# A change to a kernel

A Trainium2 kernel in raw Bass. Each change is traced through the code before it is run; then its result is given, and at the end why.

## The inputs

From the reference program:

~~~python
D_MODEL = 2048
BATCH = 1
SEQ = 256
DEPTH = 1
HEAD_DIM = 64
A_HEADS = 8
A_WIDTH = A_HEADS * HEAD_DIM
CHUNK = 128
B_WIDTH = 768
CONV_WIDTH = 3
DILATION_PATTERNS = ((128, 1), (512, 4), (2048, 16))
C_HEADS_PER_PATTERN = 4
C_HEADS = C_HEADS_PER_PATTERN * len(DILATION_PATTERNS)
C_WIDTH = C_HEADS * HEAD_DIM
D_MIX = A_WIDTH + B_WIDTH + C_WIDTH
PROJ_SIZES = (A_WIDTH, A_WIDTH, B_WIDTH, B_WIDTH, B_WIDTH, C_WIDTH, C_WIDTH, C_WIDTH)
PROJ_SPLITS = tuple(int(s) for s in np.cumsum(PROJ_SIZES)[:-1])
D_IN_PROJ = sum(PROJ_SIZES)
D_FF = 4 * D_MODEL
EPS = 1e-6
GRID_W = 64
MIX_W = D_MODEL
RWKV_W = MIX_W // 2
ATTN_W = MIX_W - RWKV_W
RWKV_HEADS = RWKV_W // HEAD_DIM
ATTN_Q_HEADS = ATTN_W // HEAD_DIM
ATTN_KV_HEADS = 4
KV_GROUPS = ATTN_Q_HEADS // ATTN_KV_HEADS
KV_W = ATTN_KV_HEADS * HEAD_DIM
DECAY_LORA = 96
AAA_LORA = 96
GATE_LORA = 256
GN_EPS = 64e-5
ROPE_THETA = 10000.0
ROPE_AXIS_DIM = HEAD_DIM // 2
Q_BLOCK = 128
NORM_EPS = 1e-6
PEER_HEADS = 8
def setup_inputs(seed=0):
    out = dict(first_inputs(seed))
    for name, value in second_inputs(seed + 1).items():
        if name != "x":
            out[name + "_2"] = value
    return out
def setup_inputs(seed=0):
    import zlib
    import numpy as np
    out = dict(_drawn_inputs(seed))
    spreads = {}
    factors = {'q_norm': 8.0,
     'k_norm': 8.0,
     'mlp_norm': 3.332,
     'w2_2': 6.513,
     'a0_2': 7.324,
     'lnx_w_2': 64.0,
     'lnx_b_2': 64.0,
     'q_norm_w_2': 23.938,
     'k_norm_w_2': 26.242,
     'norm1_w_2': 6.675,
     'norm2_w_2': 64.0,
     'normf_w_2': 7.742,
     'k_k_2': 3.886}
    for name, (base, spread) in spreads.items():
        noise = np.random.default_rng([zlib.crc32(name.encode()), seed]).standard_normal(out[name].shape)
        drawn = base * np.exp(spread * noise) if base else spread * noise
        out[name] = __import__('jax').numpy.asarray(drawn.astype(out[name].dtype))
    for name, factor in factors.items():
        out[name] = (out[name] * factor).astype(out[name].dtype)
    return out
~~~

## The kernel

This version passes the check below. Parts that the changes do not touch are left out, as marked.

~~~python
from contextlib import ExitStack
import numpy as np
import concourse.bass as bass
from concourse import mybir
from concourse.alu_op_type import AluOpType as ALU
F32 = mybir.dt.float32
BF16 = mybir.dt.bfloat16
U32 = mybir.dt.uint32
ACT = mybir.ActivationFunctionType
AX = mybir.AxisListType.X
P = 128
T = 256
D = 2048
KD = D // P
HD = 64
EPS = 1e-6
GN_EPS = 64e-5
# ... lines 18 to 23 stand in the diff
LOWEST = -3.0e38
STAGES = [("w_in", 44, 2), ("w_out", 16, 2), ("mlp_in", 64, 2), ("mlp_out", 16, 8),
          ("w_in2", 42, 2), ("w_out2", 16, 2), ("w_pq", 16, 2), ("u_tab", 128, 2), ("v_tab", 16, 16)]
UNIT0, BLOCK0 = {}, {}
_u = _b = 0
for _name, _n, _per in STAGES:
    UNIT0[_name] = _u
    BLOCK0[_name] = _b - 88
# ... lines 32 to 45 left out
def build(nc, A):
    V, S_, PE, G_ = nc.vector, nc.scalar, nc.tensor, nc.gpsimd
    with ExitStack() as ctx:
        def sb(name, words):
            return ctx.enter_context(nc.sbuf_tensor(name, [P, words], F32))
        def sem(name):
            return ctx.enter_context(nc.semaphore(name))
        wring = sb("wring", RING * BLK)
        sring = sb("sring", RING * BLK)
        xT = sb("xT", KD * T)
        hbuf = sb("hbuf", KD * T)
# ... lines 57 to 61 left out
        ps = ctx.enter_context(nc.psum_tensor("ps", [P, 8, 512], F32))
        wv = wring[:, :].rearrange("p (s k n) -> p s k n", s=RING, k=HALF)
        sv = sring[:, :].bitcast(BF16).rearrange("p (s v k n) -> p s v k n", s=RING, v=2, k=HALF)
        x3 = xT[:, :].rearrange("p (c t) -> p c t", t=T)
        hv = hbuf[:, :].bitcast(BF16).rearrange("p (v c t) -> p v c t", v=2, c=KD)
        h_hi, h_lo = hv[:, 0], hv[:, 1]
        ident, ones, blockones, iota = (cst[:, i * P:(i + 1) * P] for i in range(4))
        def words(base, n, inner=None, buf=arena):
            v = buf[:, base:base + n]
            return v if inner is None else v.rearrange("p (c t) -> p c t", t=inner)
# ... lines 72 to 123 left out
        cosT, sinT, perm = words(31264, 256), words(31520, 256), words(31776, 128)
        ksum = words(0, 2048, T, buf=hbuf)
        PCM = words(2048, 1024, P, buf=hbuf)
        SP_ = words(3072, 1024, P, buf=hbuf)
# ... lines 128 to 133 stand in the diff
        PR2 = words(10752, 32 * T, T)
        yA = words(18944, 2048, T)
        rtmp = words(26624, 512, T)
        qcos = words(10752, 10 * T, T)
        vtok2 = words(27136, 512, 256)
        PT2 = words(27648, 1024, 512)
        g_negm, g_den = words(2592, 32, buf=aux), words(2624, 32, buf=aux)
        gq8 = words(2656, 1, buf=aux)
# ... lines 142 to 158 left out
        ET = words(0, 768, T, buf=aux)
        OH = words(768, 2048, buf=aux).rearrange("p (s v t n) -> p s v t n", s=4, v=2, t=2)
        gl = words(1792, 512, T, buf=aux)
        gm = words(2304, 512, T, buf=aux)
# ... lines 163 to 170 stand in the diff
        freed = sem("psum_freed")
        dve = sem("dve_chain")
        sq_ready, ms_ready, m_ready, rt_ready = sem("sq_ready"), sem("ms_ready"), sem("m_ready"), sem("rt_ready")
        hf_ready, hhi_ready, h_ready = sem("hf_ready"), sem("hhi_ready"), sem("h_ready")
        tr_ready, tr_freed = sem("vtok_ready"), sem("vtok_copied")
        sq_heads = sem("sq_heads")
        hs_ready, hm_ready, hrt_ready, hr_ready = sem("headsum_ready"), sem("headmean_ready"), sem("headroot_ready"), sem("headrstd_ready")
        bc_ready, bc_used = sem("bcast_ready"), sem("bcast_used")
# ... lines 179 to 184 left out
        relu_done, hidhi_done, hid_done = sem("relu_done"), sem("hidhi_done"), sem("hid_done")
# ... lines 186 to 190 left out
        zl_ready, zl_used = sem("lora_sums_ready"), sem("lora_sums_used")
# ... lines 192 to 204 left out
        oh_ready, ohg_ready, raw_gated, raw_out, raw_hi, raw_done = sem("onehots_ready"), sem("onehots_gated"), sem("raw_gated"), sem("raw_out"), sem("raw_hi"), sem("raw_done")
        g_mm, g_out, gm_done = sem("gates_ready"), sem("gates_copied"), sem("gated")
# ... lines 207 to 215 left out
        def banks_before(site):
            return sum(BANKS[x] for x in SITES[:SITES.index(site)])
        def time_chunk(g):
            return g if g < 4 else 7 - g
        block = ctx.enter_context(nc.Block())
        def stage_done(name):
            return UNIT0[name] + UNITS[name]
        def for_units(e, name, make_part, take_out, first=0, stop=None):
            n, per = UNITS[name], PER[name]
            end = stop or n
            def pair(i, last):
                for r in range(2):
                    for j in range(per):
                        if not (last and per * r + RING + j >= 2 * per):
                            make_part(i, per * r + RING + j, (per * r + j) % RING)
                    take_out(2 * i + r, r)
            with e.Fori(first // 2, end // 2 - 1) as i:
                pair(i, False)
            pair(end // 2 - 1, end == n)
        def lo_part(e, E, name):
            b0, per = BLOCK0[name], PER[name]
            def make(i, k, slot):
                e.wait_ge(hi_done, 2 * per * i + (b0 + k + 1))
                E.tensor_tensor(sv[:, slot, 1], wv[:, slot], sv[:, slot, 0], ALU.subtract).then_inc(lo_done, 1)
# ... lines 240 to 252 stand in the diff
                for p in range(RING):
                    sp.wait_ge(f_mm, RING * i + (p - RING + 1))
                    load(w, RING * i + p, p)
            for name, units, per in STAGES[1:]:
                b0, w = BLOCK0[name], A[name]
                first = 0
                if name == "w_out":
                    first = 1
                    for s in range(RING):
                        sp.wait_ge(f_mm, FP32_BLOCKS - RING + s + 1)
                        load(w, s, s)
                with sp.Fori(first, units * per // RING) as i:
                    for p in range(RING):
                        sp.wait_ge(lo_done, RING * i + (b0 + p - RING + 1))
                        load(w, RING * i + p, p)
        @block.scalar
        def _(act):
            def hi_part(name):
                b0, per = BLOCK0[name], PER[name]
                def make(i, k, slot):
                    act.wait_ge(w_arrived[slot], (16 * 2 * per // RING) * i + 16 * (FP32_BLOCKS + b0 + k - slot) // RING + 16)
                    if b0 + k >= RING or not isinstance(i, int):
                        act.wait_ge(blk_mm, 2 * per * i + (b0 + k - RING + 1))
                    S_.activation(sv[:, slot, 0], wv[:, slot], ACT.Copy).then_inc(hi_done, 1)
                return make
            def ahead(name):
                for k in range(RING):
# ... lines 280 to 287 stand in the diff
                if n in (1, 2, 3):
                    for j in range(4):
                        act.wait_ge(hf_ready, 4 * n + j + 1)
                        S_.activation(h_hi[:, 4 * j:4 * j + 4], scr[:, 4 * j:4 * j + 4], ACT.Copy).then_inc(hhi_ready, 1)
            def split_hi(n, groups):
# ... lines 293 to 303 stand in the diff
                    act.wait_ge(f_mm, 4 * i + (2 * r + 2))
                    S_.activation(pT[:, 2 * i + r], ps[:, r, 0:T], ACT.Copy).then_inc(freed, 1)
            ahead("w_out")
            act.wait_ge(freed, 44)
            S_.activation(qk_sq, pT[:, 26:38], ACT.Square).then_inc(sq_heads, 1)
            for tt in range(2):
                act.wait_ge(tr_ready, tt + 1)
                S_.activation(vtok_a[:, tt], ps[:, 2 + tt, :], ACT.Copy).then_inc(tr_freed, 1)
            for tt in range(2):
                act.wait_ge(tr_ready, 3 + tt)
                S_.activation(vtok_c[:, tt, 0:512], ps[:, 4 + 2 * tt, :], ACT.Copy).then_inc(tr_freed, 1)
                S_.activation(vtok_c[:, tt, 512:768], ps[:, 5 + 2 * tt, 0:256], ACT.Copy).then_inc(tr_freed, 1)
# ... lines 316 to 328 left out
            for hd in range(12):
# ... lines 330 to 332 left out
                S_.activation(PTs[:, hd % 2], ps[:, 2 + hd % 2, 0:384], ACT.Copy).then_inc(pt_copied, 1)
# ... lines 334 to 337 left out
            def relu(u, r):
                act.wait_ge(blk_mm, 2 * u + (BLOCK0["mlp_in"] + 2))
                act.wait_ge(freed, u + (UNIT0["mlp_in"] - 1))
# ... lines 341 to 344 left out
            for_units(act, "mlp_out", hi_part("mlp_out"), lambda u, r: None)
            ahead("w_in2")
            norm(2)
            act.wait_ge(h_ready, 8)
            act.dma_start(tail, A["cst_rw"]).then_inc(mask2_in, 16)
            act.dma_start(lora, A["lora"][0]).then_inc(lora_in, 16)
            def scale_z(u, r):
                act.wait_ge(blk_mm, 2 * u + (BLOCK0["w_in2"] + 2))
                S_.activation(pT2[:, u], ps[:, r, 0:T], ACT.Copy, scale=c0[:, bass.ds(u, 1)]).then_inc(z_scaled, 1)
            S_.preload_act_table(ACT.Copy)
            for_units(act, "w_in2", hi_part("w_in2"), scale_z)
            ahead("w_out2")
            act.wait_ge(freed, stage_done("w_in2"))
            S_.activation(pT2[:, WL:WL + 2], pT2[:, WL:WL + 2], ACT.Tanh).then_inc(lin_ready, 1)
# ... lines 359 to 369 stand in the diff
                    act.wait_ge(yg_done, 4)
                    act.dma_start(lora, A["lora"][1]).then_inc(lora_in, 16)
                for c in range(8):
                    act.wait_ge(zl_ready, 8 * d + c // 2 + 1)
                    S_.activation(lw[:, c], ps[:, c // 2, (c % 2) * T:(c % 2 + 1) * T], ACT.Sigmoid, bias=col("w0", 8 * d + c)).then_inc(zl_used, 1)
# ... lines 375 to 380 stand in the diff
                S_.activation(lw, LL, ACT.Exp, scale=DECAY).then_inc(e_ready, 1)
                act.wait_ge(e_used, d + 1)
                S_.activation(EE, LL, ACT.Exp, scale=-DECAY)
                S_.activation(PC, PC, ACT.Exp, scale=-DECAY).then_inc(e_ready, 1)
                for g in range(4 * d, 4 * d + 4):
                    for n, what in enumerate(("v0", "bg1", "bg0", "v1")):
                        j = int(what[-1])
                        if what[0] == "v":
                            act.wait_ge(vt_ready, 2 * g + j + 1)
                            S_.activation(UV[64:128, 4 * j:4 * j + 4], ps[64:128, 6 + j, :].rearrange("p (c t) -> p c t", t=P), ACT.Copy).then_inc(vt_copied, 1)
                        else:
                            act.wait_ge(bt_ready, 2 * g + n)
                            S_.activation(BGt[:, 4 * j:4 * j + 4], ps[:, 4 + j, :].rearrange("p (c t) -> p c t", t=P), ACT.Copy).then_inc(bt_copied, 1)
                    for j in range(2):
                        act.wait_ge(n0_ready, 2 * g + j + 1)
                        S_.activation(Mc[:, 4 * j:4 * j + 4], ps[:, j, 0:T].rearrange("p (c t) -> p c t", t=HD), ACT.Copy).then_inc(n0_done, 1)
                    for l in range(5):
                        if l < 4:
                            for j in range(2):
                                act.wait_ge(m_mm, 8 * g + 2 * l + j + 1)
                                S_.activation(Mc[:, 4 * j:4 * j + 4], ps[:, 2 + j, 0:T].rearrange("p (c t) -> p c t", t=HD), ACT.Copy).then_inc(mc_done, 1)
                        for j in range(2):
                            act.wait_ge(mt_mm, 10 * g + 2 * l + j + 1)
                            S_.activation(MT[:, 4 * j:4 * j + 4], ps[:, 4 + j, :].rearrange("p (c t) -> p c t", t=P), ACT.Copy).then_inc(mt_done, 1)
                    for j in range(2):
                        act.wait_ge(r_ready, 2 * g + j + 1)
                        S_.activation(RS[:, 4 * j:4 * j + 4], ps[:, 6 + j, 0:T].rearrange("p (c t) -> p c t", t=HD), ACT.Copy, scale=-1.0).then_inc(rs_done, 1)
            act.wait_ge(yg_done, 8)
            act.wait_ge(bd_done, 8)
            act.dma_start(lora, A["gate_w"]).then_inc(lora_in, 16)
            act.dma_start(words(31264, 640), A["cst_rope"]).then_inc(rope_in, 16)
            S_.activation(sq2[:, 0:10], pT2[:, Q0:Q0 + 10], ACT.Square).then_inc(sq_heads, 1)
            root("gqa", 768)
            act.wait_ge(bc_used, banks_before("gqa"))
            S_.activation(sq2[:, 0:8], YS, ACT.Square).then_inc(sq_heads, 1)
# ... lines 416 to 425 left out
            for pc in range(8):
                for odd in range(2):
                    act.wait_ge(g_pt, 2 * pc + odd + 1)
                    S_.activation(PT2[:, odd], ps[:, odd, :], ACT.Copy).then_inc(g_ptc, 1)
# ... lines 430 to 433 left out
            act.dma_start(skT, A["subkeys"].rearrange("p (h n) -> p h n", n=P)).then_inc(sk_in, 16)
# ... lines 435 to 437 left out
            def copy_q(u, r):
                act.wait_ge(blk_mm, 2 * u + (BLOCK0["w_pq"] + 2))
                S_.activation(qT2[:, u], ps[:, r, 0:T], ACT.Copy).then_inc(freed, 1)
            S_.preload_act_table(ACT.Copy)
            for_units(act, "w_pq", hi_part("w_pq"), copy_q)
            ahead("u_tab")
            for j in range(8):
                act.wait_ge(ks_ready, j + 1)
                S_.activation(s1[:, j // 4, 4 * (j % 4):4 * (j % 4) + 4], ps[:, (2 + j) % 8, :].rearrange("p (h n) -> p h n", n=P), ACT.Copy).then_inc(ks_copied, 1)
            def gelu_raw(u, r):
                act.wait_ge(blk_mm, 2 * u + (BLOCK0["u_tab"] + 2))
                S_.activation(G3[:, u + (P - RAW)], ps[:, r, 0:T], ACT.Gelu).then_inc(freed, 1)
            S_.preload_act_table(ACT.Gelu)
            for_units(act, "u_tab", hi_part("u_tab"), gelu_raw, 0, RAW)
            act.wait_ge(gd_ready, 1)
            S_.activation(e12g[:, 2], e12g[:, 2], ACT.Exp).then_inc(ge_ready, 1)
            act.wait_ge(slotsT, 1)
# ... lines 455 to 470 stand in the diff
            for j in range(4):
                act.wait_ge(hf_ready, 17 + j)
                act.dma_start(A["out"][:, 4 * j * T:(4 * j + 4) * T], words(28672 + 4 * j * T, 4 * T)).then_inc(out_done, 16)
            act.wait_ge(out_done, 64)
        @block.gpsimd
        def _(pool):
            pool.wait_ge(sguw_in, 16)
            G_.affine_select(out=sguw, in_=sguw, compare_op=ALU.is_ge, fill=0.0, base=0,
                             pattern=[[0, 8], [1, P]], channel_multiplier=-1).then_inc(sguw_ready, 1)
            def squares(n, name):
                u0, b = UNIT0[name], KD * (n - 1)
                pool.wait_ge(hf_ready, 4 * n)
                G_.memset(n_acc, 0.0).then_inc(acc0, 1)
                pool.wait_ge(acc0, n)
                with pool.Fori(0, KD // 2) as i:
                    for r in range(2):
                        pool.wait_ge(freed, 2 * i + (u0 + r + 1))
                        G_.tensor_tensor(n_sq[:, r], x3[:, 2 * i + r], x3[:, 2 * i + r], ALU.mult).then_inc(sq_chunk, 1)
# ... lines 489 to 491 left out
                        G_.tensor_tensor(n_acc, n_acc, n_sq[:, r], ALU.add).then_inc(acc_done, 1)
            squares(1, "w_out")
            squares(2, "mlp_out")
            for g in range(8):
# ... lines 496 to 498 left out
                if g % 4 == 0:
# ... lines 500 to 504 left out
                    G_.tensor_tensor(GG, kd.rearrange("p c (k t) -> p (c k) t", t=64), lw.rearrange("p c (k t) -> p (c k) t", t=64), ALU.mult).then_inc(prep2_done, 1)
                    if d == 1:
                        G_.tensor_tensor(ksum, ksum, LL, ALU.add).then_inc(prep2_done, 1)
# ... lines 508 to 511 left out
                    G_.memset(TR, 0.0).then_inc(tr0, 1)
                for l in range(6):
# ... lines 514 to 516 left out
                    if l == 2:
                        pool.wait_ge(t_done, 12 * g + 4)
                        if g % 4 == 0:
                            G_.memset(BD, 0.0).then_inc(bd0, 1)
# ... lines 521 to 523 left out
                        G_.tensor_tensor(PCM, PC[:, :, k].unsqueeze(2).to_broadcast([P, 8, P]), blockones.unsqueeze(1).to_broadcast([P, 8, P]), ALU.mult).then_inc(pcm_done, 1)
                        pool.wait_ge(pcm_done, g + 1)
                        G_.tensor_tensor(SP_, BD, PCM, ALU.mult).then_inc(sp_done, 1)
# ... lines 527 to 530 left out
                    for odd in range(2):
# ... lines 532 to 534 left out
                        G_.tensor_tensor(TR[b:b + HD, l % 2, :, b:b + HD], Tp[b:b + HD], lev[b:b + HD, l].unsqueeze(1).to_broadcast([HD, 8, HD]), ALU.mult).then_inc(t_done, 1)
            pool.wait_ge(t_done, 96)
            pool.wait_ge(rope_in, 16)
            pool.wait_ge(bc_used, banks_before("rope"))
            G_.tensor_tensor(qcos, pT2[:, Q0:Q0 + 10], cosT.unsqueeze(1).to_broadcast([P, 10, T]), ALU.mult).then_inc(cos_done, 1)
            squares(3, "w_out2")
# ... lines 541 to 550 stand in the diff
        def _(v):
            chain = [0]
            def link(ins):
                chain[0] += 1
                ins.then_inc(dve, 1)
                v.wait_ge(dve, chain[0])
            def ahead(name):
                for k in range(RING):
                    lo_part(v, V, name)(0, k, k)
            def rsqrt(y, m, y0, t, last):
                link(V.scalar_tensor_tensor(t, y0, -0.5, y0, ALU.mult, ALU.mult))
                link(V.tensor_tensor(t, t, m, ALU.mult))
                ins = V.scalar_tensor_tensor(y, t, 1.5, y0, ALU.add, ALU.mult)
                link(ins) if last is None else ins.then_inc(last, 1)
            def norm(n, gain):
                v.wait_ge(ms_ready, n + 1)
                V.tensor_scalar(n_m, ps[:, 7, 0:T], 1.0 / D, EPS, ALU.mult, ALU.add).then_inc(m_ready, 1)
                v.wait_ge(rt_ready, n + 1)
                rsqrt(n_y, n_m, n_s, n_t, None)
                for j in range(5):
                    if j < 4:
                        for c in range(4 * j, 4 * j + 4):
                            ins = V.scalar_tensor_tensor(scr[:, c], x3[:, c], col(gain, c), n_y, ALU.mult, ALU.mult)
                        ins.then_inc(hf_ready, 1)
                    if n in (1, 2, 3) and j:
                        v.wait_ge(hhi_ready, 4 * (n - 1) + j)
                        V.tensor_tensor(h_lo[:, 4 * j - 4:4 * j], scr[:, 4 * j - 4:4 * j], h_hi[:, 4 * j - 4:4 * j],
                                        ALU.subtract).then_inc(h_ready, 1)
            def split_lo(n, groups):
                for j in range(4):
                    v.wait_ge(yhi_ready, 4 * n + j + 1)
                    V.tensor_tensor(h_lo[:, 4 * j:4 * j + 4], groups[j], h_hi[:, 4 * j:4 * j + 4], ALU.subtract).then_inc(y_split, 1)
            def add_to_x(name):
                def take(u, r):
                    v.wait_ge(blk_mm, PER[name] * u + (BLOCK0[name] + PER[name]))
# ... lines 586 to 592 stand in the diff
                if n < 3:
                    v.wait_ge(sq_ready, n + 2)
                if n:
                    v.wait_ge(sq_added, n)
                V.tensor_tensor(scr[:, 0:w], scr[:, 0:w], scr[:, at:at + w], ALU.add).then_inc(sq_added, 1)
            norm(0, "attn_norm")
            V.memset(zpad[:, :, 0:2], 0.0)
            v.wait_ge(freed, 26)
# ... lines 601 to 612 left out
            v.wait_ge(mask_in, 48)
# ... lines 614 to 624 left out
            for j in range(6):
                v.wait_ge(bc_ready, j + 1)
                V.scalar_tensor_tensor(pT[:, 26 + 2 * j:28 + 2 * j], pT[:, 26 + 2 * j:28 + 2 * j], col("q_norm" if j < 3 else "k_norm"),
                                       ps[:, (4 + j) % 8, :].rearrange("p (c t) -> p c t", t=T), ALU.mult, ALU.mult).then_inc(bc_used, 1)
# ... lines 629 to 667 left out
            v.wait_ge(freed, stage_done("w_out"))
            norm(1, "mlp_norm")
            def square(u, r):
                v.wait_ge(relu_done, u + 1)
                V.scalar_tensor_tensor(sqr[:, r], ps[:, r, 0:T], 0.0, rl[:, r], ALU.max, ALU.mult).then_inc(freed, 1)
                v.wait_ge(freed, u + (UNIT0["mlp_in"] + 1))
                V.tensor_copy(hid[:, 0, u], sqr[:, r]).then_inc(hidhi_done, 1)
                v.wait_ge(hidhi_done, u + 1)
# ... lines 676 to 680 left out
            v.wait_ge(freed, stage_done("mlp_out"))
            norm(2, "norm1")
            def shift_z(u, r):
                v.wait_ge(z_scaled, u + 1)
                V.scalar_tensor_tensor(pT2[:, u, 1:T], ps[:, r, 0:T - 1], par[:, bass.ds(u + PCOL["mu_prev"], 1)],
                                       pT2[:, u, 1:T], ALU.mult, ALU.add).then_inc(z_prev, 1)
                v.wait_ge(z_prev, u + 1)
                V.scalar_tensor_tensor(pT2[:, u, 0:T - 1], ps[:, r, 1:T], par[:, bass.ds(u + PCOL["mu_next"], 1)],
                                       pT2[:, u, 0:T - 1], ALU.mult, ALU.add).then_inc(freed, 1)
            for_units(v, "w_in2", lo_part(v, V, "w_in2"), shift_z)
            ahead("w_out2")
            v.wait_ge(freed, stage_done("w_in2"))
            link(V.tensor_scalar(gq8, col("q_norm2"), HD ** -0.5, None, ALU.mult))
            def from_banks(site, n, fn):
                b = banks_before(site)
                for j in range(n):
                    v.wait_ge(bc_ready, b + j + 1)
                    fn(j, ps[:, 2 + j, :].rearrange("p (c t) -> p c t", t=T)).then_inc(bc_used, 1)
# ... lines 699 to 705 stand in the diff
                ins = V.tensor_scalar(dst[:, 0:512], ps[0:8, first, :], scale, add, ALU.mult, op)
                if n > 512:
                    ins = V.tensor_scalar(dst[:, 512:n], ps[0:8, rest, 0:n - 512], scale, add, ALU.mult, op)
# ... lines 709 to 723 stand in the diff
            V.tensor_tensor(idc, ident[:, 0:HD], ident[:, HD:P], ALU.add).then_inc(idc_ready, 1)
            v.wait_ge(idc_ready, 1)
            def triangles(g):
                v.wait_ge(tp_ready, g + 1)
                V.tensor_tensor(Tp, ps[:, 7, :].rearrange("p (c t) -> p c t", t=HD), wmask[:, g // 4, 0:HD].unsqueeze(1).to_broadcast([P, 8, HD]), ALU.mult).then_inc(tp_done, 1)
            for d in range(2):
                v.wait_ge(zl_used, 16 * d + 8)
                for c in range(8):
                    ins = V.tensor_tensor_scan(LL[:, c], restart, lw[:, c], 0.0, ALU.mult, ALU.add)
                link(ins)
                link(V.tensor_copy(PC, LL.rearrange("p c (k t) -> p c k t", t=64)[:, :, :, 63]))
                if d == 1:
# ... lines 736 to 741 stand in the diff
                v.wait_ge(zl_used, 16 * d + 16)
                kd = ksum if d == 0 else LL
                if d == 1:
                    v.wait_ge(e_ready, 6)
# ... lines 746 to 749 left out
                link(V.tensor_tensor(aa, kk, aa, ALU.mult))
                v.wait_ge(e_ready, 3 * d + 3)
                V.tensor_tensor(B_, by64(aa), by64(lw), ALU.mult).then_inc(prep_done, 1)
                for g in range(4 * d, 4 * d + 4):
                    k = time_chunk(g)
                    mask = wmask[:, d].unsqueeze(1).to_broadcast([P, 4, P])
                    if g % 4 == 0:
                        triangles(g)
                    for q in range(4):
                        odd, half = q // 2, q % 2
                        if q == 2:
                            v.wait_ge(t_done, 12 * g + 2)
                            V.tensor_tensor(MT, ident.unsqueeze(1).to_broadcast([P, 8, P]), TR[:, 0], ALU.subtract).then_inc(nt0, 1)
                        v.wait_ge(ws_ready, 4 * g + q + 1)
                        V.tensor_tensor(WW[:, 4 * half:4 * half + 4, odd], ps[:, q, :].rearrange("p (c t) -> p c t", t=P), mask, ALU.mult).then_inc(w_done, 1)
                    for l in range(5):
                        for j in range(2):
                            v.wait_ge(x_ready, 10 * g + 2 * l + j + 1)
                            x = ps[:, j, 0:T].rearrange("p (c t) -> p c t", t=HD)
                            if l < 4:
                                V.tensor_tensor(Yc[:, 4 * j:4 * j + 4], idc.unsqueeze(1).to_broadcast([P, 4, HD]), x, ALU.subtract).then_inc(yt_done, 1)
# ... lines 771 to 796 left out
            from_banks("mean", 4, lambda j, f: V.tensor_tensor(YS[:, 2 * j:2 * j + 2], YS[:, 2 * j:2 * j + 2], f, ALU.subtract))
# ... lines 798 to 801 left out
            from_banks("gqa", 5, lambda j, f: V.scalar_tensor_tensor(pT2[:, Q0 + 2 * j:Q0 + 2 * j + 2], pT2[:, Q0 + 2 * j:Q0 + 2 * j + 2],
                                                                     gq8 if j < 4 else col("k_norm2"), f, ALU.mult, ALU.mult))
# ... lines 804 to 898 left out
            V.tensor_tensor(gate, gate, gsum.unsqueeze(3).to_broadcast([P, 2, 8, 16]), ALU.mult).then_inc(slots_ready, 1)
            v.wait_ge(et_done, 2)
            def gate_raw(i, r):
                v.wait_ge(g_out, 8 * i + (r + 1))
                raw = G3[:, P - RAW:P, bass.ds(16 * i + 2 * r, 2)]
                V.tensor_tensor(raw, raw, ps[:, 2 + r % 4, 0:T].rearrange("p (t e) -> p e t", t=2)[:, P - RAW:P], ALU.mult).then_inc(raw_gated, 1)
            def onehots(i, waits):
                for r in range(8):
                    if waits or r >= 4:
                        v.wait_ge(g_mm, 8 * i + (r - 3))
                    V.tensor_tensor(OH[:, r % 4], iota.unsqueeze(1).unsqueeze(1).to_broadcast([P, 2, 2, P]),
                                    ET[:, 0:2, bass.ds(16 * i + 2 * r, 2)].unsqueeze(3).to_broadcast([P, 2, 2, P]), ALU.is_equal).then_inc(oh_ready, 1)
                    if r >= 3:
                        gate_raw(i, r - 3)
                    elif waits:
# ... lines 914 to 919 left out
            v.wait_ge(g_out, T // 2)
            v.wait_ge(raw_gated, T // 2)
            def gated(u, r):
                v.wait_ge(freed, u + (UNIT0["u_tab"] + 1))
                V.tensor_tensor(gm[:, r], gl[:, r], G3[:, u - RAW], ALU.mult).then_inc(gm_done, 1)
                v.wait_ge(gm_done, u + (1 - RAW))
                V.tensor_copy(Gb[:, u - RAW, 0], gm[:, r]).then_inc(hidhi_done, 1)
                v.wait_ge(hidhi_done, u + (65 - RAW))
                V.tensor_tensor(Gb[:, u - RAW, 1], gm[:, r], Gb[:, u - RAW, 0], ALU.subtract).then_inc(hid_done, 1)
            def gated_and_split(u, r):
                gated(u, r)
                V.tensor_copy(gr[:, r], G3[:, u + (P - 2 * RAW)]).then_inc(raw_out, 1)
                v.wait_ge(raw_out, u + (1 - RAW))
# ... lines 933 to 939 stand in the diff
            v.wait_ge(freed, stage_done("v_tab"))
            norm(4, "normf")
        @block.tensor
        def _(pe):
            mm, tr = PE.matmul, PE.transpose
            def norm(n):
                if n:
                    pe.wait_ge(acc_done, KD * n)
                    ins = mm(ps[:, 7, 0:T], ones, n_acc, start=True, stop=True)
                else:
                    pe.wait_ge(sq_added, 5)
                    ins = mm(ps[:, 7, 0:T], ones, scr[:, 0], start=True, stop=True)
                ins.then_inc(ms_ready, 1)
            def product(name, hi, lo, first=0, stop=None, parts_ready=None):
                n, per, b0, u0 = UNITS[name], PER[name], BLOCK0[name], UNIT0[name]
                def pair(i, by_group):
                    for r in range(2):
                        pe.wait_ge(freed, 2 * i + (u0 + r - 1))
                        for j in range(per):
                            slot = (per * r + j) % RING
                            pe.wait_ge(lo_done, 2 * per * i + (b0 + per * r + j + 1))
                            for k in range(HALF):
                                kt = j * HALF + k
                                first, last = kt == 0, kt == per * HALF - 1
                                if by_group and r == 0 and kt % 4 == 0:
                                    pe.wait_ge(parts_ready[0], parts_ready[1] + kt // 4 + 1)
# ... lines 966 to 968 left out
                            ins.then_inc(blk_mm, 1)
# ... lines 970 to 973 left out
            def from_h(name, first=0, stop=None, parts_ready=None):
                product(name, lambda kt: h_hi[:, kt], lambda kt: h_lo[:, kt], first, stop, parts_ready)
            pe.wait_ge(const_in, 32)
            norm(0)
            def w_in_pair(i, waits):
                for r in range(2):
                    if waits:
                        pe.wait_ge(freed, 2 * i + (r - 1))
                    for j in range(2):
                        pe.wait_ge(w_arrived[2 * r + j], 16 * i + 16)
                        for k in range(HALF):
                            kt = HALF * j + k
# ... lines 986 to 1040 left out
            for hd in range(12):
# ... lines 1042 to 1048 left out
                mm(ps[b:b + HD, o, P:T], vtok_c[:, 1, hd * HD:(hd + 1) * HD], PTs[:, hd % 2, T:T + P], start=False, stop=True).then_inc(pv_ready, 1)
# ... lines 1050 to 1056 left out
            pe.wait_ge(freed, stage_done("w_in2"))
            def head_sums(site, src, n):
                if site != "gqa":
                    pe.wait_ge(hr_ready, SUMS.index(site))
                for c in range(n):
                    g = c // 4
                    bank = (7 if g < 2 else 1) if site == "gqa" else 0
                    ins = mm(ps[0:8, bank, (g % 2) * T:(g % 2 + 1) * T], sel8[:, c % 4], src[:, c], start=c % 4 == 0, stop=c % 4 == 3 or c == n - 1)
                ins.then_inc(hs_ready, 1)
            def to_channels(site, n, fn):
                pe.wait_ge(bc_used, banks_before(site))
                for c in range(n):
                    ins = fn(ps[:, 2 + c // 2, (c % 2) * T:(c % 2 + 1) * T], c)
                    if c % 2:
# ... lines 1071 to 1085 stand in the diff
                for w in range(2):
                    for c in range(8):
                        ins = mm(ps[:, 4 * w + c // 2, (c % 2) * T:(c % 2 + 1) * T], lora[:, w * 1024 + c * P:w * 1024 + (c + 1) * P],
# ... lines 1089 to 1094 stand in the diff
                    k = time_chunk(g)
                    for c in range(8):
                        for b in (0, HD):
                            ins = mm(ps[b:b + HD, 7, c * HD:(c + 1) * HD], BG[b:b + HD, c, k, 0], AQ[b:b + HD, c, k, 0], start=True, stop=True)
# ... lines 1099 to 1215 left out
            def scores(pc):
                for m in range(4 * pc, 4 * pc + 4):
# ... lines 1218 to 1221 left out
                    mm(ps[:, 4 + odd + 2 * (q % 2), 0:T], pT2[b:b + HD, Q0 + pc, qt * P:(qt + 1) * P], pT2[b:b + HD, KK0 + pc // 4], start=True, stop=True).then_inc(g_sc, 1)
# ... lines 1223 to 1243 left out
            from_h("w_out2", parts_ready=(y_split, 4))
            norm(3)
            from_h("w_pq", parts_ready=(h_ready, 8))
            pe.wait_ge(freed, stage_done("w_pq"))
            pe.wait_ge(sk_in, 16)
            for j in range(8):
                for hp in range(4 * (j % 4), 4 * (j % 4) + 4):
                    ins = mm(ps[:, (2 + j) % 8, (hp % 4) * P:(hp % 4 + 1) * P], qT2[:, hp, (j // 4) * P:(j // 4 + 1) * P], skT[:, hp], start=True, stop=True)
                ins.then_inc(ks_ready, 1)
            pe.wait_ge(ks_copied, 8)
            from_h("u_tab", 0, RAW)
            pe.wait_ge(slots_ready, 1)
            for n in range(3):
                for u in range(2):
# ... lines 1258 to 1275 stand in the diff
            norm(4)
    return nc
def blocks(w):
    k, n = w.shape
    return np.ascontiguousarray(w.reshape(k // (HALF * P), HALF, P, n // P, P).transpose(3, 0, 2, 1, 4)).reshape(-1, P, BLK)
# ... lines 1281 to 1358 left out
_INS = ["cst_main", "cst_sel", "dmask", "cst_rw", "cst_rope", "params", "x", "sgu_w", "sgu_b", "lora", "gate_w", "subkeys",
        "w_in", "w_out", "mlp_in", "mlp_out", "w_in2", "w_out2", "w_pq", "u_tab", "v_tab"]
def kernel(**inputs):
# ... lines 1362 to 1365 left out
    A = {n: nc.dram_tensor("in_" + n, arrays[n].shape, F32, kind="ExternalInput").ap() for n in _INS}
    A["out"] = nc.dram_tensor("out", (P, KD * T), F32, kind="ExternalOutput").ap()
# ... lines 1368 to 1371 left out
~~~

## The check

Each version is built for the chip and then run in the instruction-level simulator with its race detector on. The run must end, and the outputs must be finite and agree with the reference within bounds. A version can fail by a data race, a semaphore race, a deadlock, NaN or inf, wrong values, a read of memory that it has not written, or a refusal by the build. The simulator fills memory that was never written with NaN and refuses most reads of bytes that still belong to an earlier tile.

## Change 1, to the kernel above

~~~diff
--- before.py
+++ after.py
@@ -18,6 +18,7 @@
 HALF = 8
 BLK = HALF * P
 RAW = 28
+LATE = 4
 RING = 4
 DECAY = float(np.exp(-0.5))
 NEG = -1e30
@@ -128,6 +129,10 @@
         kk = words(0, 2048, T, buf=aux)
         hA = [words(21248 + 768 * i, 768)[0:8] for i in range(3)]
         hB = [words(18944 + 768 * i, 768)[0:8] for i in range(3)]
+        hK = [words(2048 + 512 * i, 512, buf=hbuf)[0:8] for i in range(3)]
+        def factors_of(site):
+            return {"gqa": hB, "kk": hK}.get(site, hA)
+        kk_sq = words(10752, 2048, T)
         sq2 = words(24064, 2560, T)
         rb = words(0, 2048, T)
         bv = words(25088, 2048, T)
@@ -163,8 +168,11 @@
         gr = words(768, 512, T, buf=aux)
         G3 = words(0, 32768, T)
         Gb = arena[:, :].bitcast(BF16).rearrange("p (e v t) -> p e v t", v=2, t=T)
+        def late(q):
+            return ps[:, 6 + q // 2, (q % 2) * T:(q % 2 + 1) * T]
         w_arrived = [sem(f"w_arrived{i}") for i in range(RING)]
-        const_in, x_in, mask_in, sguw_in = sem("const_in"), sem("x_in"), sem("mask_in"), sem("sguw_in")
+        const_in, mask_in, sguw_in = sem("const_in"), sem("mask_in"), sem("sguw_in")
+        x_in = [sem(f"x_in{j}") for j in range(4)]
         f_mm = sem("f_mm")
         hi_done, lo_done = sem("hi_done"), sem("lo_done")
         blk_mm = sem("blk_mm")
@@ -240,13 +248,14 @@
             return make
         @block.sync
         def _(sp):
+            for j in range(4):
+                sp.dma_start(xT[:, 4 * j * T:(4 * j + 4) * T], A["x"][:, 4 * j * T:(4 * j + 4) * T]).then_inc(x_in[j], 16)
             sp.dma_start(cst[:, :], A["cst_main"]).then_inc(const_in, 16)
             sp.dma_start(par[:, :], A["params"]).then_inc(const_in, 16)
-            sp.dma_start(xT[:, :], A["x"]).then_inc(x_in, 16)
             def load(src, s, slot):
                 sp.dma_start(wring[:, slot * BLK:(slot + 1) * BLK], src[s]).then_inc(w_arrived[slot], 16)
             w = A["w_in"]
-            sp.wait_ge(x_in, 16)
+            sp.wait_ge(x_in[3], 16)
             for s in range(RING):
                 load(w, s, s)
             with sp.Fori(1, FP32_BLOCKS // RING) as i:
@@ -280,8 +289,8 @@
                     hi_part(name)(0, k, k)
             def norm(n):
                 if n == 0:
-                    act.wait_ge(x_in, 16)
                     for j in range(4):
+                        act.wait_ge(x_in[j], 16)
                         S_.activation(scr[:, 4 * j:4 * j + 4], x3[:, 4 * j:4 * j + 4], ACT.Square).then_inc(sq_ready, 1)
                 act.wait_ge(m_ready, n + 1)
                 S_.activation(n_s, n_m, ACT.Abs_reciprocal_sqrt).then_inc(rt_ready, 1)
@@ -293,11 +302,11 @@
                 for j in range(4):
                     act.wait_ge(y_ready, Y_WAITS[n][j])
                     S_.activation(h_hi[:, 4 * j:4 * j + 4], groups[j], ACT.Copy).then_inc(yhi_ready, 1)
+            norm(0)
             act.dma_start(words(21504, 1536), A["dmask"]).then_inc(mask_in, 16)
             act.dma_start(words(23040, 1024), A["sgu_w"]).then_inc(sguw_in, 16)
             act.dma_start(words(24064, 512), A["sgu_b"]).then_inc(mask_in, 16)
             act.dma_start(words(2048, 544, buf=aux), A["cst_sel"]).then_inc(mask_in, 16)
-            norm(0)
             S_.preload_act_table(ACT.Copy)
             with act.Fori(0, UNITS["w_in"] // 2) as i:
                 for r in range(2):
@@ -359,11 +368,10 @@
             S_.activation(pT2[:, GL:GL + 2], pT2[:, GL:GL + 2], ACT.Sigmoid).then_inc(lin_ready, 1)
             def root(site, n):
                 act.wait_ge(hm_ready, ROOTS.index(site) + 1)
-                h = hB if site == "gqa" else hA
+                h = factors_of(site)
                 S_.activation(h[1][:, 0:n], h[0][:, 0:n], ACT.Abs_reciprocal_sqrt).then_inc(hrt_ready, 1)
             act.wait_ge(kk0_ready, 1)
-            S_.activation(sq2[:, 0:8], kk, ACT.Square).then_inc(sq_heads, 1)
-            root("kk", 512)
+            S_.activation(kk_sq, kk, ACT.Square).then_inc(sq_heads, 1)
             for d in range(2):
                 if d == 1:
                     act.wait_ge(bd_done, 4)
@@ -375,6 +383,8 @@
                 for c in range(8):
                     act.wait_ge(zl_ready, 8 * d + 4 + c // 2 + 1)
                     S_.activation(aa[:, c], ps[:, 4 + c // 2, (c % 2) * T:(c % 2 + 1) * T], ACT.Sigmoid, bias=col("a0", 8 * d + c)).then_inc(zl_used, 1)
+                if d == 0:
+                    root("kk", 512)
                 act.wait_ge(L_ready, d + 1)
                 S_.activation(EE, lw, ACT.Exp, scale=-DECAY).then_inc(e_ready, 1)
                 act.wait_ge(e_ready, 3 * d + 1)
@@ -455,16 +465,22 @@
             S_.activation(ET[:, 0:2], ps[:, 2, :].rearrange("p (v t) -> p v t", v=2), ACT.Copy).then_inc(et_done, 1)
             S_.activation(ET[:, 2], ps[:, 3, 0:T], ACT.Copy).then_inc(et_done, 1)
             S_.preload_act_table(ACT.Copy)
-            with act.Fori(0, T // 16) as i:
-                for r in range(8):
-                    act.wait_ge(g_mm, 8 * i + (r + 1))
-                    S_.activation(G3[:, 0:P - RAW, bass.ds(16 * i + 2 * r, 2)], ps[:, 2 + r % 4, 0:T].rearrange("p (t e) -> p e t", t=2)[:, 0:P - RAW], ACT.Copy).then_inc(g_out, 1)
+            with act.Fori(0, LATE // 2) as i:
+                for n in range(64):
+                    act.wait_ge(g_mm, 64 * i + (n + 1))
+                    S_.activation(G3[:, 0:P - RAW, bass.ds(128 * i + 2 * n, 2)], ps[:, 2 + n % 4, 0:T].rearrange("p (t e) -> p e t", t=2)[:, 0:P - RAW], ACT.Copy).then_inc(g_out, 1)
+                    if n % 16 == 15:
+                        hi_part("u_tab")(i + (RAW // 2 + 1), n // 16, n // 16)
             def gelu(u, r):
                 act.wait_ge(blk_mm, 2 * u + (BLOCK0["u_tab"] + 2))
                 act.wait_ge(hidhi_done, u + (63 - RAW))
                 S_.activation(gl[:, r], ps[:, r, 0:T], ACT.Gelu).then_inc(freed, 1)
             S_.preload_act_table(ACT.Gelu)
-            for_units(act, "u_tab", hi_part("u_tab"), gelu, RAW)
+            for q in range(LATE):
+                act.wait_ge(blk_mm, 2 * (RAW + q) + (BLOCK0["u_tab"] + 2))
+                act.wait_ge(hidhi_done, q + 63)
+                S_.activation(gl[:, q % 2], late(q), ACT.Gelu).then_inc(freed, 1)
+            for_units(act, "u_tab", hi_part("u_tab"), gelu, RAW + LATE)
             ahead("v_tab")
             for_units(act, "v_tab", hi_part("v_tab"), lambda u, r: None)
             norm(4)
@@ -541,10 +557,12 @@
             for k in range(RING):
                 lo_part(pool, G_, "u_tab")(0, k, k)
             for_units(pool, "u_tab", lo_part(pool, G_, "u_tab"), lambda u, r: None, 0, RAW)
-            with pool.Fori(0, T // 16) as i:
-                for r in range(8):
-                    pool.wait_ge(oh_ready, 8 * i + (r + 1))
-                    G_.tensor_tensor(OH[:, r % 4, 1], OH[:, r % 4, 1], ET[:, 2, bass.ds(16 * i + 2 * r, 2)].unsqueeze(2).to_broadcast([P, 2, P]), ALU.mult).then_inc(ohg_ready, 1)
+            with pool.Fori(0, LATE // 2) as i:
+                for n in range(64):
+                    pool.wait_ge(oh_ready, 64 * i + (n + 1))
+                    G_.tensor_tensor(OH[:, n % 4, 1], OH[:, n % 4, 1], ET[:, 2, bass.ds(128 * i + 2 * n, 2)].unsqueeze(2).to_broadcast([P, 2, P]), ALU.mult).then_inc(ohg_ready, 1)
+                    if n % 16 == 15:
+                        lo_part(pool, G_, "u_tab")(i + (RAW // 2 + 1), n // 16, n // 16)
             pool.wait_ge(hid_done, 64 + P - RAW)
             squares(4, "v_tab")
         @block.vector
@@ -586,7 +604,8 @@
                     V.tensor_tensor(x3[:, u], x3[:, u], ps[:, r, 0:T], ALU.add).then_inc(freed, 1)
                 return take
             v.wait_ge(const_in, 32)
-            v.wait_ge(x_in, 16)
+            for j in range(4):
+                v.wait_ge(x_in[j], 16)
             link(V.tensor_tensor(c0[:, :], par[:, PCOL["mu_prev"]:PCOL["mu_prev"] + 42], par[:, PCOL["mu_next"]:PCOL["mu_next"] + 42], ALU.add))
             link(V.tensor_scalar(c0[:, :], c0[:, :], -1.0, 1.0, ALU.mult, ALU.add))
             for n, (w, at) in enumerate(((4, 4), (4, 8), (4, 12), (2, 2), (1, 1))):
@@ -699,7 +718,7 @@
                 v.wait_ge(bc_used, b + n)
             def head_sums(site, n, scale, add):
                 v.wait_ge(hs_ready, SUMS.index(site) + 1)
-                h = hB if site == "gqa" else hA
+                h = factors_of(site)
                 dst = h[0 if site in ROOTS else 2]
                 sem_, op = (hm_ready, ALU.max if site == "kk" else ALU.add) if site in ROOTS else (hr_ready, ALU.add)
                 first, rest = (7, 1) if site == "gqa" else (0, 1)
@@ -709,15 +728,11 @@
                 ins.then_inc(sem_, 1)
             def head_factors(site, n):
                 v.wait_ge(hrt_ready, ROOTS.index(site) + 1)
-                m, y0, y = (t[:, 0:n] for t in (hB if site == "gqa" else hA))
+                m, y0, y = (t[:, 0:n] for t in factors_of(site))
                 rsqrt(y, m, y0, y, None if site == "kk" else hr_ready)
             for c in range(8):
                 ins = V.tensor_scalar(kk[:, c], pT2[:, K0 + c], col("k_k", c), None, ALU.mult)
             ins.then_inc(kk0_ready, 1)
-            head_sums("kk", 512, 1.0, 1e-30)
-            head_factors("kk", 512)
-            V.tensor_scalar(hA[2][:, 0:512], hA[2][:, 0:512], 1e12, None, ALU.min).then_inc(hr_ready, 1)
-            from_banks("kk", 4, lambda j, f: V.tensor_tensor(kk[:, 2 * j:2 * j + 2], kk[:, 2 * j:2 * j + 2], f, ALU.mult))
             def by64(t):
                 return t.rearrange("p c (k t) -> p (c k) t", t=64)
             v.wait_ge(mask2_in, 16)
@@ -736,6 +751,11 @@
                     link(V.tensor_tensor(LL, lw, LL, ALU.subtract))
                     link(V.tensor_tensor(by64(LL), by64(LL), PC.rearrange("p c k -> p (c k)").unsqueeze(2).to_broadcast([P, 32, 64]), ALU.add))
                 V.tensor_tensor(lw, LL, lw, ALU.subtract).then_inc(L_ready, 1)
+                if d == 0:
+                    head_sums("kk", 512, 1.0, 1e-30)
+                    head_factors("kk", 512)
+                    V.tensor_scalar(hK[2][:, 0:512], hK[2][:, 0:512], 1e12, None, ALU.min).then_inc(hr_ready, 1)
+                    from_banks("kk", 4, lambda j, f: V.tensor_tensor(kk[:, 2 * j:2 * j + 2], kk[:, 2 * j:2 * j + 2], f, ALU.mult))
                 v.wait_ge(e_ready, 3 * d + 1)
                 A_, B_ = (b[:, :, :, 0].rearrange("p c k t -> p (c k) t") for b in (AQ, BG))
                 V.tensor_tensor(A_, by64(kk), by64(EE), ALU.mult).then_inc(e_used, 1)
@@ -933,7 +953,9 @@
                 V.tensor_copy(Gb[:, u + (P - 2 * RAW), 0], gr[:, r]).then_inc(raw_hi, 1)
                 v.wait_ge(raw_hi, u + (1 - RAW))
                 V.tensor_tensor(Gb[:, u + (P - 2 * RAW), 1], gr[:, r], Gb[:, u + (P - 2 * RAW), 0], ALU.subtract).then_inc(raw_done, 1)
-            for_units(v, "u_tab", lo_part(v, V, "u_tab"), gated_and_split, RAW, 2 * RAW)
+            for u in range(RAW, RAW + LATE):
+                gated_and_split(u, u % 2)
+            for_units(v, "u_tab", lo_part(v, V, "u_tab"), gated_and_split, RAW + LATE, 2 * RAW)
             for_units(v, "u_tab", lo_part(v, V, "u_tab"), gated, 2 * RAW)
             ahead("v_tab")
             for_units(v, "v_tab", lo_part(v, V, "v_tab"), add_to_x("v_tab"))
@@ -1071,15 +1093,11 @@
                         ins.then_inc(bc_ready, 1)
             def heads_back(site, n):
                 pe.wait_ge(hr_ready, SUMS.index(site) + 1)
-                y = (hB if site == "gqa" else hA)[2]
+                y = factors_of(site)[2]
                 to_channels(site, n, lambda out, c: mm(out, selT8[:, c % 4], y[:, (c // 4) * T:(c // 4 + 1) * T], start=True, stop=True))
-            pe.wait_ge(sq_heads, 2)
-            head_sums("kk", sq2, 8)
-            heads_back("kk", 8)
             for d in range(2):
                 pe.wait_ge(lora_in, 16 * d + 16)
                 pe.wait_ge(lin_ready, 2)
-                pe.wait_ge(bc_used, banks_before("mean"))
                 if d == 1:
                     pe.wait_ge(bd_done, 4)
                     pe.wait_ge(yg_done, 4)
@@ -1089,6 +1107,13 @@
                                  pT2[:, (AL if w else WL) + d], start=True, stop=True)
                         if c % 2:
                             ins.then_inc(zl_ready, 1)
+                if d == 0:
+                    pe.wait_ge(sq_heads, 2)
+                    pe.wait_ge(zl_used, 2)
+                    head_sums("kk", kk_sq, 8)
+                    pe.wait_ge(zl_used, 12)
+                    heads_back("kk", 8)
+                    pe.wait_ge(zl_used, 16)
                 pe.wait_ge(prep_done, d + 1)
                 pe.wait_ge(prep2_done, 2 * d + 1)
                 for g in range(4 * d, 4 * d + 4):
@@ -1258,18 +1283,29 @@
                     ins = tr(ps[:, 2 + n // 2, (n % 2) * T + u * P:(n % 2) * T + (u + 1) * P], e12g[:, n, u], ident)
             ins.then_inc(slotsT, 1)
             pe.wait_ge(et_done, 2)
-            def gates(i, waits):
-                for r in range(8):
-                    pe.wait_ge(ohg_ready, 8 * i + (r + 1))
-                    if waits or r >= 4:
-                        pe.wait_ge(raw_gated, 8 * i + (r - 3))
-                    for t in range(2):
-                        ins = mm(ps[:, 2 + r % 4, t * P:(t + 1) * P], OH[:, r % 4, 0, t], OH[:, r % 4, 1, t], start=True, stop=True)
-                    ins.then_inc(g_mm, 1)
-            gates(0, False)
-            with pe.Fori(1, T // 16) as i:
-                gates(i, True)
-            from_h("u_tab", RAW)
+            def gates(n):
+                pe.wait_ge(ohg_ready, n + 1)
+                if n >= 4:
+                    pe.wait_ge(raw_gated, n - 3)
+                for t in range(2):
+                    ins = mm(ps[:, 2 + n % 4, t * P:(t + 1) * P], OH[:, n % 4, 0, t], OH[:, n % 4, 1, t], start=True, stop=True)
+                ins.then_inc(g_mm, 1)
+            for block in range(2 * LATE):
+                q, j = block // 2, block % 2
+                k = 0
+                for n in range(16):
+                    gates(16 * block + n)
+                    if n % 3 < 2 and k < HALF:
+                        if k == 0:
+                            pe.wait_ge(lo_done, BLOCK0["u_tab"] + 2 * RAW + block + 1)
+                        kt = HALF * j + k
+                        mm(late(q), sv[:, block % RING, 0, k], h_hi[:, kt], start=kt == 0, stop=False)
+                        mm(late(q), sv[:, block % RING, 0, k], h_lo[:, kt], start=False, stop=False)
+                        ins = mm(late(q), sv[:, block % RING, 1, k], h_hi[:, kt], start=False, stop=kt == KD - 1)
+                        k += 1
+                        if k == HALF:
+                            ins.then_inc(blk_mm, 1)
+            from_h("u_tab", RAW + LATE)
             pe.wait_ge(hid_done, 64 + P - RAW)
             pe.wait_ge(raw_done, RAW)
             product("v_tab", lambda kt: Gb[:, kt, 0], lambda kt: Gb[:, kt, 1])
~~~

### Trace

1. The diff, in order.
- `LATE = 4`.
- `hK` (hbuf words 2048..3583), `factors_of`, `kk_sq` (arena 10752..12799).
- `late(q)`: halves of PSUM banks 6 and 7. `x_in` becomes four semaphores.
- Sync: x goes in four DMAs, before the constants.
- Scalar: `norm(0)` moves ahead of four DMAs, and the square of `kk` targets `kk_sq`. `root("kk")` moves behind the sigmoids of d=0. The gate loop becomes 2 trips of 64 with an added `hi_part`. Four late gelus come next, and `for_units` starts at 32.
- GpSimd: the same 2 by 64 loop with an added `lo_part`.
- Vector: four x waits, the kk head work moved behind `L_ready`, units 28..31 done without weight parts, and `for_units` from 32.
- Tensor: kk sums and broadcasts moved after the lora products and a `bc_used` wait removed. 128 unrolled gates are interleaved with u_tab blocks 56..63, and `from_h` starts at 32.

2. Does anything read x before its quarter lands? The scalar square j waits `x_in[j]`. Vector waits all four before its first use. The loader waits only `x_in[3]`, but it writes `wring`, a different tensor. `norm(0)` needs `m_ready` 1, which follows from `const_in`, x and `sq_added`, and none of these depends on the delayed DMAs. Closed.

3. kk sums in bank 0. The lora products fill banks 0..7. `pe.wait_ge(zl_used, 2)` means c=0 and c=1 of bank 0 were read, so `head_sums` may write there. `heads_back` writes banks 2..5. `zl_used` 12 is 8 reads of banks 0..3 plus 4 reads of banks 4 and 5, which is exact. The later matmuls wait `zl_used` 16 and `prep_done` 1, and Vector raises `prep_done` after `from_banks("kk")` has waited on its own `bc_used`. This replaces the removed wait. Closed.

4. Is there a cycle there? Scalar finishes 16 sigmoids, then waits `hm_ready`. Vector waits `zl_used` 8, scans, raises `L_ready`, then waits `hs_ready`. Tensor needs `sq_heads` 2, raised by scalar before the loop. Scalar's root raises `hrt_ready`, Vector raises `hr_ready`, and Tensor broadcasts. Each wait has an earlier producer, so no cycle.

5. Memory for kk. `hK` lies in the old `h_lo` half, beside `ksum` (0..2047). `h_lo` was last read by w_in2, closed by `freed` at `stage_done("w_in2")`. PCM and SP_ overlap it, but the printed pool lines write them at l == 2 of a group, after `t_done` 4 and so after the prepared chunk. For `kk_sq` the addresses of lw, aa and EE are left out. The printed order makes `EE` follow `root("kk")`, hence follow the sums. Any clash with lw or aa cannot be judged.

6. Late PSUM use. Blocks of 16 gates place k on n = 0,1,3,4,6,7,9,10, which is 8 steps. q=0 uses the left half of bank 6, q=1 the right, and q=2 and q=3 use bank 7. The start of q=1 clears bits of the whole bank, but q=0 is already complete, and by the Trainium skill's PSUM page only bits are cleared, not data. Scalar reads bank 6 only after its loop has waited `g_mm` 128. The last late matmul is issued at n=10 of the last block, before the last gate, and matmuls complete in program order (the Trainium skill, TensorE page). No PSUM collision.

7. `gl` overlaps OH slot 2 (aux 1792) and `gm` overlaps slot 3. The first late gelu follows `g_mm` 128, so OH has been read. `hidhi_done` 63, 64, 65, 66 match the old `u + 35`. `freed` moves from base+28 to base+32. Tensor's unit 32 waits base+31. Closed.

8. Weight blocks of u_tab. The raw stage ends with pair 13, which prepares blocks 56..59. In the gate loop, `(i + 15, m, m)` gives blocks 60+m in trip 0 and 64+m in trip 1, slot m. Block 60's hi part waits for `blk_mm` of b0+57, so block 56 is finished. Tensor's late block 4 needs `lo_done` b0+61, raised by GpSimd at n=15. GpSimd raises `ohg_ready` 16 before that lo part, so the gates that scalar needs are not held. No deadlock, and hi/lo overwrites of slots follow `blk_mm`.

9. Who increments `lo_done`, and in what order? GpSimd does blocks 60..67. Its last, block 67, comes after `ohg_ready` number 128, at the end of trip 1. It waits `hi_done` b0+68 and then increments `lo_done` to b0+68. Vector's first is pair 16: `make_part(16, 4, 0)`, block 68, which waits `hi_done` b0+69. Is the GpSimd increment for 67 ordered before Vector's for 68?

10. Following Vector's predecessors. `g_out` 128 and `raw_gated` 128 depend on `ohg_ready` 128, which GpSimd raised before lo part 67. Units 28..31 wait on `freed`, raised by scalar's late gelus, and those wait on `blk_mm` up to b0+64 and on `hidhi_done` from Vector itself. None comes from GpSimd's lo 67.

11. Scalar's hi part for block 68 waits `blk_mm` at 64 + b0 + 1 = b0+65, so block 64 must be multiplied. Tensor's block 64 waits `lo_done` b0+65, and `freed` base+31, which rests on the late gelus of step 10. The loader's fetch of block 68 into slot 0 also waits `lo_done` b0+65. So neither path passes through block 67's lo part, nor does anything on Vector.

12. Consequence. After `lo_done` reaches b0+67, two increments can come next: GpSimd's for block 67 and Vector's for block 68. Tensor's wait for block 67, `lo_done >= b0 + 68`, can be met by either. If Vector's comes first, Tensor reads `sv[:, 3, 1]` while GpSimd still writes it. The loader's wait for the next fill of slot 3 is `b0 + 68` too, so `wring` slot 3 could also be refilled under GpSimd's read. In the likely timing GpSimd finishes first, since scalar does four gelus in between, but nothing enforces this.

13. Was this handoff ordered before? Formerly GpSimd's last lo part was block 59, issued before its entire gate loop. Vector's block 60 came after `raw_gated` 128, which rests on `ohg_ready`. In w_pq to u_tab, scalar's `copy_q` waits for all w_pq products before `ahead("u_tab")`, so Vector's last lo part is complete first. The new handoff alone lacks such a link. By contrast GpSimd's lo parts 64..66 precede later `ohg_ready` increments and are ordered.

14. Weighing. The x split, kk move, late banks and counts hold as far as printed. The one fault is the unordered change of incrementer on `lo_done` at blocks 67 and 68. Values in one simulated timing would probably be right, so the forecast is that the race detector reports a semaphore wait that different increments can meet, with a data race on `sv` or `wring` as its shadow.

Verdict before the run: it fails with a semaphore race (chance of passing: 17 in 100).

### Result

The version failed with a semaphore race.

~~~text
SemaphoreRace: DVE (I-6360) increments semaphore 113:lo_done from 504 to 505 and is not ordered after SP (I-13691)'s wait for it >= 504, which can be met by Pool (I-4076) (incremented it to 504) and also by this update: on hardware the wait may pass after either.
~~~

## Trying a fix

Steps 9 to 12 found this fault. With `BLOCK0["u_tab"]` at 436, 504 is Pool's count for block 67, and DVE's 505 is block 68. SP's wait is the slot 3 refill. Vector needs a wait for 504 before its first weight part.

~~~diff
--- before.py
+++ after.py
@@ -956,4 +956,5 @@
             for u in range(RAW, RAW + LATE):
                 gated_and_split(u, u % 2)
+            v.wait_ge(lo_done, BLOCK0["u_tab"] + 2 * (RAW + LATE) + RING)
             for_units(v, "u_tab", lo_part(v, V, "u_tab"), gated_and_split, RAW + LATE, 2 * RAW)
             for_units(v, "u_tab", lo_part(v, V, "u_tab"), gated, 2 * RAW)
~~~

The new wait asks for 436 + 64 + 4 = 504, which Pool alone can supply, so every later Vector increment follows the increments that the waits of SP and Tensor count. Pool's block 67 needs scalar's part in the gate loop and the product of block 63, neither of which needs Vector past its late units, so no cycle appears. The remaining risk is a hidden clash in the moved `kk` work, where some address lines are left out. Chance of passing: 88 in 100.

The patched version passed the check.

The run confirms the wait: the semaphore race is gone and nothing it hid showed in the check; the patched version was not run on a chip. The patch cures the fault and keeps every part of change 1. It gives up only the overlap of Vector's work from its part for block 68 on with GpSimd's part for block 67. The same wait ahead of `for u in range(RAW, RAW + LATE):` would also order them, but would hold back the four late units.

## Why change 1 failed

The rule decides the case: an increment that a `>=` wait did not count is safe when it is ordered after that wait, or after the increments that the wait counted; Vector's increment to 505 was ordered after neither.

Before the change, GpSimd's last `lo_part` of `u_tab`, for block 59, preceded its whole gate loop, and Vector's block 60 followed `raw_gated` 128, which rests on `ohg_ready`.

A chip could be harmed, though this was not run. Engines run in parallel and meet only through semaphores (the Trainium skill, architecture page). An early Vector increment could let slot 3 of `wring` be reloaded under GpSimd's read, and could let Tensor read an unfinished `sv[:, 3, 1]`.

The trace in hindsight. Steps 9 to 12 decided it, and they hold. The wait that the message names is the loader's, which step 12 gave second, after Tensor's wait for the same value.

The counts of steps 3, 6 and 8 hold as well: pair 13 ends at block 59, the gate loop prepares 60 to 67, the eight matmul steps fall on n = 0, 1, 3, 4, 6, 7, 9, 10, and `zl_used` 12 is 8 + 4.

Step 5 left a clash of `kk_sq` with `lw` or `aa` open because their addresses are left out. The patched version keeps those lines, so its pass settles that doubt for the check. Step 14's remark on the values in one timing was a guess.

To carry over. When a change moves the last increments of a shared counting semaphore on one engine past the signal that used to order the next engine's increments, check for a path to the next engine's first one, either from that last increment or from every wait that the next engine's increment could meet in its place.
